# A change to a kernel

A Trainium2 kernel in Tile. Each change is traced through the code before it is run; then its result is given, and at the end why.

## The inputs

From the reference program:

~~~python
D_MODEL = 1024
BATCH = 1
SEQ = 1024
DEPTH = 1
DEC_BATCH = 8
DEC_SEQ = 1
PAST_LEN = 4096
PAGE_SIZE = 128
N_HEADS_A = 8
HEAD_DIM_A = 64
D_ATTN = N_HEADS_A * HEAD_DIM_A
DILATED_PATTERNS = ((128, 1), (512, 4), (2048, 16))
MAX_WINDOW = 2048
NUM_BUCKETS = 32
MAX_DISTANCE = 2048
N_HEADS_B = 16
HEAD_DIM_B = 64
D_INNER = N_HEADS_B * HEAD_DIM_B
N_SSM_GROUPS = 2
HEADS_PER_GROUP = N_HEADS_B // N_SSM_GROUPS
D_STATE = 128
CONV_WIDTH = 4
SSD_CHUNK = 128
D_XBC = D_INNER + 2 * N_SSM_GROUPS * D_STATE
D_MIX = D_ATTN + D_INNER
D_IN_PROJ = 3 * D_ATTN + D_INNER + D_XBC + N_HEADS_B
N_MEM = 256
N_HEADS_X = 4
HEAD_DIM_X = D_MODEL // N_HEADS_X
D_FF = ((8 * D_MODEL // 3 + 127) // 128) * 128
EPS = 1e-6
NEG_INF = -1e30
kernel_name = "hymba_dilated_ssd_macaron_step"
~~~

The reference program's inputs, by name, type and shape:

~~~text
x_prompt: float32 [1, 1024, 1024]
x_sample: float32 [8, 1, 1024]
cache_win_k: float32 [1, 8, 2048, 8, 64]
cache_win_v: float32 [1, 8, 2048, 8, 64]
cache_conv: float32 [1, 8, 3, 1536]
state_ssm: float32 [1, 8, 16, 64, 128]
cache_mem_k: float32 [1, 8, 256, 4, 256]
cache_mem_v: float32 [1, 8, 256, 4, 256]
mem_prompt: float32 [1, 256, 1024]
rel_bias: float32 [32, 8]
g_ffn1: float32 [1, 1024]
w1_gate: float32 [1, 1024, 2816]
w1_up: float32 [1, 1024, 2816]
w1_down: float32 [1, 2816, 1024]
g_mix: float32 [1, 1024]
w_in: float32 [1, 1024, 4112]
conv_w: float32 [1, 4, 1536]
conv_b: float32 [1, 1536]
dt_bias: float32 [1, 16]
a_log: float32 [1, 16]
d_skip: float32 [1, 16]
g_ssm: float32 [1, 1024]
w_out: float32 [1, 1536, 1024]
g_mem: float32 [1, 1024]
w_ck: float32 [1, 1024, 1024]
w_cv: float32 [1, 1024, 1024]
g_cross: float32 [1, 1024]
w_cq: float32 [1, 1024, 1024]
w_co: float32 [1, 1024, 1024]
g_ffn2: float32 [1, 1024]
w2_gate: float32 [1, 1024, 2816]
w2_up: float32 [1, 1024, 2816]
w2_down: float32 [1, 2816, 1024]
g_final: float32 [1024]
~~~

## The kernel

This version passes the check below. Parts that the changes do not touch are left out, as marked.

~~~python
import math
from contextlib import ExitStack, nullcontext
import numpy as np
import concourse.bass as bass
import concourse.tile as tile
from concourse import mybir
from concourse._compat import with_exitstack
F32 = mybir.dt.float32
F32R = mybir.dt.float32r
I32 = mybir.dt.int32
AF = mybir.ActivationFunctionType
OP = mybir.AluOpType
# ... lines 13 to 16 left out
T = SEQ + NDEC
DM = 1024
DFF = 2816
KD = DM // 128
EPS = 1e-6
NEG = -1e30
TGS = ((0, 344), (344, 344), (688, 344))
NTT = SEQ // 128
PA = 388
GR = ((0, PA), (PA, PA), (2 * PA, T - 2 * PA))
# ... lines 27 to 29 left out
FACTOR_ENG = "PPPPDDPPPPPPDP"
SQUARE_ENG = "DAAAAAADAAA"
WEIGHT_DVE = "0600075424654875"
ROWS = ("g_ffn1", "g_mix", "g_cross", "g_ffn2", "g_mem", "g_ssm", "conv_b", "conv_w", "g_final")
# ... lines 34 to 38 left out
def _shape_constants():
# ... lines 40 to 50 left out
    row = np.arange(128)
    heads = ((row % 8)[:, None] == (np.arange(512) // 64)[None]) & (row % 32 < 16)[:, None]
    tok = np.where(row % 32 < 16, row % 32 // 8 * 4 + row // 32, -1)
    tokens = np.stack([tok, row // 8], 1)[:, :, None] == np.arange(8)
# ... lines 55 to 58 left out
def tile_step(ctx, tc, a, o):
# ... lines 60 to 67 left out
    st = {}
    def phase(es, side="left", **pools):
        for key, bufs in pools.items():
# ... lines 71 to 75 left out
        tag, bufs = (("x1", 4), ("x1", 4), ("x2", 2), ("x3", 2))[k // 2]
        return xp.tile([128, T], dt, name=name, tag=tag, bufs=bufs)
    def H(tag, name, dt=F32):
        return st["hp"].tile([128, 1040], dt, name=name, tag=tag, bufs=3)
    def tmp(name, tag=None, shape=(128, 344), dt=F32, bufs=None):
        return st["tp"].tile(list(shape), dt, name=name, tag=tag or name, bufs=bufs)
    def ring(tag, bufs, width):
        return lambda n=344: tp.tile([128, width], F32, name=tag, tag=tag, bufs=bufs)[:, :n]
    sq_, acc_, g1_, u1_ = ring("tu", 4, PA), ring("ts", 3, PA), ring("tg", 2, PA), ring("tv", 2, 344)
    ip = sq_(128).bitcast(I32)
    nc.gpsimd.iota(ip, pattern=[[1, 128]], base=0, channel_multiplier=-1)
    ident = cp.tile([128, 128], F32, name="ident")
    nc.vector.tensor_scalar(ident, ip, 0.0, None, op0=OP.is_equal)
    triu = cp.tile([128, 128], F32, name="triu")
    nc.vector.tensor_scalar(triu, ip, 0.0, None, op0=OP.is_ge)
    one_d = cp.tile([128, 1], F32, name="one_d")
    nc.vector.memset(one_d, 1.0 / DM)
    one_g = cp.tile([128, 1], F32, name="one_g")
    nc.vector.memset(one_g, 1.0 / 512)
    pp = pool(name="psum", bufs=1, space=PSUM)
    def PD(name="pd"):
        return pp.tile([128, 512], F32, name=name, tag="d", bufs=3)
    def PT(name="pt"):
        return pp.tile([128, 4, 128], F32, name=name, tag="t", bufs=2)
    def PO(name="po"):
        return pp.tile([128, 512], F32, name=name, tag="o", bufs=1)
    pair = ExitStack()
    def banks(shape, bufs):
        pair.close()
        st["n"] = st.get("n", 0) + 1
        st["pair"] = pair.enter_context(tc.tile_pool(name=f"pair{st['n']}", bufs=bufs, space=PSUM, reuse_waits="tile"))
        st["shape"], st["bufs"] = shape, bufs
    def PS(name="ps"):
        return st["pair"].tile(list(st["shape"]), F32, name=name, tag="s", bufs=st["bufs"])
    ctx.push(pair)
    banks((128, 512), 2)
    flat = lambda p: p.rearrange("p a b -> p (a b)")
    cols = {name: i * 8 for i, name in enumerate(ROWS[:6])}
    cols["g_final"] = 108
    vin = sq_(128)[:116]
    nc.scalar.dma_start(vin, a["rows"])
    gv = cp.tile([128, 116], F32, name="gv")
    pv = PT("pv")
    nc.tensor.transpose(pv[:, 0, :116], vin, ident[:116, :116])
    nc.vector.tensor_copy(gv, pv[:, 0, :116])
    def gain(name, k):
        c = cols[name] + k
        return gv[:, c:c + 1]
    def rstd(out, ms):
        pn, n = out.shape
        v, y, w = (cp.tile([128, 12], F32, name=nm, tag=nm, bufs=4)[:pn, :n] for nm in ("rs_v", "rs_y", "rs_w"))
        nc.vector.tensor_scalar(v, ms, EPS, None, op0=OP.add)
        nc.vector.tensor_scalar(w.bitcast(I32), v.bitcast(I32), 1, None, op0=OP.logical_shift_right)
        nc.vector.tensor_scalar(y.bitcast(I32), w.bitcast(I32), -1.0, float(0x5f3759df), op0=OP.mult, op1=OP.add)
        for i in range(3):
            nc.vector.scalar_tensor_tensor(w, y, -0.5, y, op0=OP.mult, op1=OP.mult)
            nc.vector.tensor_mul(w, w, v)
            nc.vector.scalar_tensor_tensor(out if i == 2 else y, w, 1.5, y, op0=OP.add, op1=OP.mult)
    def rstd_start(acc, one):
        n = acc.shape[1]
        parts = -(-n // 128)
        w = -(-n // parts)
        pf = flat(PT("prow"))
        for j in range(parts):
            q = min(j * w, n - w)
            nc.tensor.matmul(pf[:w, 500 + j:501 + j], acc[:, q:q + w], one, start=True, stop=True)
        c = cp.tile([128, 4], F32, name="rs_c", tag="rs_c", bufs=4)
        rstd(c[:w, :parts], pf[:w, 500:500 + parts])
        def finish():
            pf = flat(PT("prow"))
            for j in range(parts):
                q = min(j * w, n - w)
                nc.tensor.transpose(pf[:, q:q + w], c[:w, j:j + 1].to_broadcast([w, 128]), ident[:w, :w])
            return pf[:, :n]
        return finish
    def rstd_row(acc, one):
        return rstd_start(acc, one)()
    def stats(groups, acc, sq):
        return {"groups": groups, "acc": [acc(n) for _, n in groups], "sq": sq,
                "r": rp.tile([128, T], F32, name="r", tag="r")}
    def norm(g, **kw):
        return {"g": g, "xh": [A(f"xh{k}") for k in range(KD)], "xl": [A(f"xl{k}") for k in range(KD)], **kw}
    def nstat(N, x, k, ti, eng=nc.gpsimd):
        t0, n = N["groups"][ti]
        s = slice(t0, t0 + n)
        acc = N["acc"][ti]
        q = N["sq"](n) if k else acc
        nc.scalar.activation(q, x[k][:, s], AF.Square)
        if k:
            N["add", ti] = (nc.vector if k == KD - 1 else eng).tensor_add(acc, acc, q).ins
        if k == KD - 1:
            row = rstd_start(acc, one_d)
            N["row", ti] = lambda: nc.scalar.copy(N["r"][:, s], row())
            if not N.get("later"):
                N["row", ti]()
    def nsplit(N, x, k, s):
        g, h, l = gain(N["g"], k), N["xh"][k][:, s], N["xl"][k][:, s]
        nc.scalar.activation(h, x[k][:, s], AF.Copy, scale=g)
        nc.vector.scalar_tensor_tensor(l, x[k][:, s], g, h.bitcast(F32), op0=OP.mult, op1=OP.subtract)
    def wt(name, dt):
        return wp.tile([128, 1024], dt, name=name, tag="w", bufs=4)
    def wload(src, dve=0, dst=None):
        raw = wp.tile([128, 1040], F32, name="wr", tag="wr", bufs=2)
        w = src.shape[1] * (src.shape[2] if len(src.shape) == 3 else 1)
        d = raw[:, :w]
        if len(src.shape) == 3:
            d = d.rearrange("p (k c) -> p k c", c=src.shape[2])
        nc.sync.dma_start(d, src)
        hi, lo = dst or (wt(nm, F32R) for nm in ("wh", "wl"))
        nc.scalar.copy(hi[:, :w], raw[:, :w])
        cut = dve * w // 8
        for e, q in ((nc.vector, slice(0, cut)), (nc.gpsimd, slice(cut, w))):
            if q.start < q.stop:
                e.tensor_sub(lo[:, q], raw[:, q], hi[:, q].bitcast(F32))
        return hi, lo
    def blk(W, k, n=128):
        return W[0][:, k * n:(k + 1) * n], W[1][:, k * n:(k + 1) * n]
    def dense(ps, prods):
        last, i = len(prods) * 3 - 1, 0
        for (wh, wl), (h, l) in prods:
            for w, v in ((wh, h), (wh, l), (wl, h)):
                nc.tensor.matmul(ps, w, v, start=i == 0, stop=i == last)
                i += 1
    def cols_of(w, c, n=128):
        return w.rearrange("(k p) n -> p k n", p=128)[:, :, c:c + n]
    P0, P1, R = (slice(t0, t0 + n) for t0, n in GR)
    NR = GR[2][1]
    MATS = ("B11", "B21", "B22", "T2", "T3", "T1", "T4")
    def pair_of(q, name, n):
        return tuple(q.tile([128, n], F32R, name=name + i) for i in "hl")
    def put(dst, src, eng):
        nc.scalar.copy(dst[0], src)
        eng.tensor_sub(dst[1], src, dst[0].bitcast(F32))
    def factors(es, side, F, names):
        phase(es, side, fr=1)
        for nm in names:
            n, w = (KD, NR) if nm == "R" else (KD // 2, PA)
            F[nm] = [pair_of(st["fr"], f"{nm}{k}", w) for k in range(n)]
# ... lines 214 to 240 stand in the diff
            normed(b, x, g, r, k, R)
            put(F["R"][k], b, nc.gpsimd if k % 2 else nc.vector)
    SUMS = {"S1": ("A21", "A22", OP.add), "S2": ("S1", "A11", OP.subtract), "S3": ("A11", "A21", OP.subtract),
            "S4": ("A12", "S2", OP.subtract)}
    def two(n):
        t = wt("fw", F32R)
        return t[:, :n], t[:, n:2 * n]
    def split(hl, src, like=lambda t: t):
        hi, lo = like(hl[0]), like(hl[1])
        st["turn"] = not st.get("turn")
        nc.scalar.copy(hi, src)
        (nc.vector if st["turn"] else nc.gpsimd).tensor_sub(lo, src, hi.bitcast(F32))
        return hl
    def raw_(src):
        t = wp.tile([128, 1040], F32, name="fraw", tag="wr", bufs=2)[:, :1024]
        st["load"] = nc.sync.dma_start(t if len(src.shape) == 2 else t.rearrange("p (k c) -> p k c", c=src.shape[2]), src).ins
        return t
    def three(ps, w, j, v, start, stop):
        js = slice(j * 128, (j + 1) * 128)
        for i, (l, m) in enumerate(((w[0], v[0]), (w[0], v[1]), (w[1], v[0]))):
            nc.tensor.matmul(ps, l[:, js], m, start=bool(start and not i), stop=bool(stop and i == 2), skip_group_check=True)
    ORDER = (("A11", 0, "B11", True), ("S2", 1, "T2", False), ("A12", 0, "B21", False), ("S3", 1, "T3", False),
# ... lines 263 to 269 stand in the diff
            if not m:
                return wt("fs", F32)
            if not held:
                held.append(rp.tile([128, T], F32, name="fs", tag="r"))
            return held[0]
        sets = [[PD("fb") for _ in range(3)] + [PO("fb")], [flat(PT("fb")) for _ in range(2)] + [PS("fb"), PS("fb")]]
        cut = lambda p: p[:, :2 * NR].rearrange("p (i t) -> p i t", t=NR)
        sets = [([p[:, :PA] for p in q[:3]], cut(q[3])) for q in sets]
        for bk, _ in sets:
            h = F["B11"][0][0]
            nc.tensor.matmul(bk[1], h[:, :128], h, start=True, stop=True, skip_group_check=True)
        def bank_set():
            st["set"] = not st.get("set")
            return sets[st["set"]]
        def add_up(name, t, at):
            p, q, op = SUMS[name]
            t[name] = dst = at
            nc.vector.tensor_tensor(dst, t[p], t[q], op=op)
            return dst
        def gate_up(m):
            q = m % 2
            g_, u_ = raw_(cols_of(wg, m * 128)), raw_(cols_of(wu, m * 128))
            t = {"A11": g_[:, :512], "A12": g_[:, 512:], "A21": u_[:, :512], "A22": u_[:, 512:]}
            bk, rb = bank_set()
            b1, b2, b3 = bk
            sums = sums_of(m)
            e = {}
            def mat(name):
                if name == "S2":
                    add_up("S1", t, sums[:, :512])
                if name in SUMS and name not in t:
                    add_up(name, t, sums[:, :512] if name == "S3" else sums[:, 512:1024])
                return split(two(512), t[name])
            def rest(name, w):
                i = name in ("A21", "A22")
                first, last = name in ("A11", "A22"), name in ("A12", "A21")
                for j in range(4):
                    three(rb[:, int(i)], w, j, F["R"][j + (4 if name in ("A12", "A22") else 0)], first and j == 0, last and j == 3)
            def rest_end():
                gr, hr = u1_(NR), u1_(NR)
                nc.scalar.activation(gr, rb[:, 0], AF.Silu)
                nc.vector.scalar_tensor_tensor(hr, rb[:, 1], 0.5, gr, op0=OP.mult, op1=OP.mult)
                put(Hd["R"][q], hr, nc.vector)
            def evac(name):
                if name == "A11":
                    nc.scalar.copy(b2, b1)
                elif name == "S2":
                    e["U2"] = acc_(PA)
                    nc.scalar.copy(e["U2"], b2)
                elif name == "A12":
                    e["g0"] = g1_(PA)
                    nc.scalar.activation(e["g0"], b1, AF.Silu)
                elif name == "S3":
                    e["U3"] = acc_(PA)
                    nc.scalar.copy(e["U3"], b2)
                elif name == "S1":
                    e["u1"] = sq_(PA)
                    nc.vector.tensor_add(e["u1"], b3, e["U3"])
                elif name == "S4":
                    g1, u1 = g1_(PA), e["u1"]
                    nc.vector.tensor_add(g1, b3, e["U2"])
                    nc.scalar.activation(g1, g1, AF.Silu)
                    nc.vector.scalar_tensor_tensor(u1, u1, 0.5, g1, op0=OP.mult, op1=OP.mult)
                    if Hd["plain"]:
                        put(Hd["B22" if q else "B12"], u1, nc.vector)
                    elif q:
                        b12, t1 = Hd["b"]
                        nc.vector.tensor_sub(t1, u1, t1)
                        put(Hd["T2"], t1, nc.vector)
                        put(Hd["B22"], u1, nc.gpsimd)
                        nc.vector.tensor_sub(b12, u1, b12)
                        put(Hd["T3"], b12, nc.gpsimd)
                elif name == "A22":
                    u0, u1 = sq_(PA), e["u1"]
                    nc.vector.scalar_tensor_tensor(u0, b2, 0.5, e["g0"], op0=OP.mult, op1=OP.mult)
                    put(Hd["B21" if q else "B11"], u0, nc.vector)
                    if Hd["plain"]:
                        pass
                    elif q:
                        t2 = Hd["b"][1]
                        nc.vector.tensor_sub(u0, u0, t2)
                        put(Hd["T4"], u0, nc.gpsimd)
                    else:
                        nc.vector.tensor_sub(u0, u1, u0)
                        put(Hd["T1"], u0, nc.gpsimd)
                        Hd["b"] = (u1, u0)
            late = m == 0
            early = {}
            for name, b, f, first in ORDER:
                if late and name == "A21":
                    continue
                if name == "S3":
                    early["S1"] = mat("S1")
                w = early.pop(name, None) or mat(name)
                if f:
                    for j in range(4):
                        three(bk[b], w, j, F[f][j], first and j == 0, j == 3)
                if f:
                    evac(name)
# ... lines 369 to 374 stand in the diff
        def down(m0):
            ra, rb_ = (raw_(wd[m * 128:(m + 1) * 128]) for m in (m0, m0 + 1))
            sums = sums_of(1)
            twice = lambda t: t.rearrange("p (i c) -> p i c", i=2)
            for c in range(2):
                cs = slice(c * 256, (c + 1) * 256)
                wa, wb = twice(ra)[:, :, cs], twice(rb_)[:, :, cs]
                t = {"A11": wa[:, 0], "A21": wa[:, 1], "A12": wb[:, 0], "A22": wb[:, 1]}
                W = {}
                def pair(names, src):
                    hi, lo = split(two(512), src, twice if len(src.shape) == 3 else (lambda x: x))
                    for i, name in enumerate(names):
                        W[name] = hi[:, i * 256:(i + 1) * 256], lo[:, i * 256:(i + 1) * 256]
                def need(name):
                    if name in W:
                        return
                    if name in ("A11", "A21"):
                        pair(("A11", "A21"), wa)
                    elif name in ("A12", "A22"):
                        pair(("A12", "A22"), wb)
                    else:
                        i = 0 if name in ("S1", "S2") else 2
                        for j, nm in enumerate((("S1", "S2"), ("S3", "S4"))[i // 2]):
                            add_up(nm, t, sums[:, (i + j) * 256:(i + j + 1) * 256])
                        pair(("S1", "S2") if i == 0 else ("S3", "S4"), sums[:, i * 256:(i + 2) * 256])
                U = []
                for u in range(2):
                    bk, r2 = bank_set()
                    U.append({"b": bk, "x": (x[2 * c + u], x[2 * c + u + 4]), "r": r2, "j": u})
                def evac(name, e):
                    b1, b2, b3 = e["b"]
                    xa, xb = e["x"]
                    add = nc.vector.tensor_add
                    if name == "A11":
                        nc.scalar.copy(b2, b1)
                    elif name == "S2":
                        add(xa[:, P1], xa[:, P1], b2)
                    elif name == "A12":
                        add(xa[:, P0], xa[:, P0], b1)
                    elif name == "S3":
                        add(xb[:, P1], xb[:, P1], b2)
                    elif name == "S1":
                        add(xb[:, P1], xb[:, P1], b3)
                    elif name == "S4":
                        add(xa[:, P1], xa[:, P1], b3)
                    elif name == "A22":
                        add(xb[:, P0], xb[:, P0], b2)
                def evac_r(name, e):
                    xa, xb = e["x"]
                    if name == "A12":
                        nc.vector.tensor_add(xa[:, R], xa[:, R], e["r"][:, 0])
                    elif name == "A22":
                        nc.vector.tensor_add(xb[:, R], xb[:, R], e["r"][:, 1])
                for name, b, f, first in (ORDER[i] for i in (0, 7, 4, 1, 2, 3, 5, 6)):
                    need(name)
                    w = W[name]
                    if f:
                        for e in U:
                            three(e["b"][b], w, e["j"], Hd[f], first, True)
                            evac(name, e)
                    if name[0] == "A":
                        i, k = int(name in ("A21", "A22")), int(name in ("A12", "A22"))
# ... lines 437 to 439 left out
        def down_last(m0):
            W = {}
            for i in range(2):
                t = raw_(wd[(m0 + i) * 128:(m0 + i + 1) * 128])
                for h, raw in enumerate((t[:, :512], t[:, 512:])):
                    W[i, h] = tuple(st["lw"].tile([128, 512], F32R, name=f"lw{j}", tag=f"lw{j}", bufs=4) for j in "hl")
                    put(W[i, h], raw, nc.gpsimd)
            for ti, (t0, n) in enumerate(GR):
                s = slice(t0, t0 + n)
                V = Hd["R"] if ti == 2 else (Hd[("B11", "B12")[ti]], Hd[("B21", "B22")[ti]])
                for b in range(KD):
# ... lines 451 to 453 left out
                    fin(b, ti)
        last = DFF // 128 - 2
        for m in range(0, DFF // 128, 2):
            for nm in MATS if m < last else ("B11", "B12", "B21", "B22"):
                Hd[nm] = tuple(hid(nm + i, F32R) for i in "hl")
            Hd["R"] = [tuple(st["fh"].tile([128, NR], F32R, name="hR" + i, tag="hR", bufs=4) for i in "hl") for _ in range(2)]
            Hd["plain"] = m == last
            for i in range(2):
                with nullcontext():
                    gate_up(m + i)
                if mid:
                    mid(m + i)
# ... lines 466 to 468 left out
            else:
                turn()
# ... lines 471 to 491 left out
    F = factors(pr_, "right", {}, MATS[:3] + ("R",))
    phase(sx, "right", sx=1)
    x = [X(k, f"x{k}") for k in range(KD)]
    r = rp.tile([128, T], F32, name="r", tag="r")
    msq, rc = (cp.tile([128, 11], F32, name=nm) for nm in ("msq", "rc"))
# ... lines 497 to 505 left out
    def w_next(i):
        if i < KD:
            src = cols_of(w_ck, i * 128)
        else:
            h, c = i % 2, (i - KD) // 2 * 256
            src = w_cv[h * 512:(h + 1) * 512].rearrange("(k p) n -> p k n", p=128)[:, :, c:c + 256]
        queue.append(wload(src, int(WEIGHT_DVE[i])))
# ... lines 513 to 516 left out
    def mem_t():
        for c in range(4):
            p = PT("pmt")
# ... lines 520 to 522 left out
            for j in range(2):
                k, src = c * 2 + j, flat(p)[:, j * 256:(j + 1) * 256]
                nc.scalar.activation(mTh(k), src, AF.Copy, scale=gain("g_mem", k))
                nc.vector.scalar_tensor_tensor(mTl(k), src, gain("g_mem", k), mTh(k).bitcast(F32), op0=OP.mult, op1=OP.subtract)
    def square(xt, i):
# ... lines 528 to 530 left out
        else:
            nc.vector.tensor_tensor_reduce(jk[:n], xt, xt, 1.0 / DM, 0.0, OP.mult, OP.add, msq[:n, i:i + 1])
    def rows_in():
        rstd(rc, msq)
        for dst, t0, t1 in ((mrow, 9, 11), (r, 0, 4), (r, 4, 8), (r, 8, 9)):
            p, w = flat(PT("prow")), 0
# ... lines 537 to 540 left out
            at = t0 * 128 if dst is r else 0
            nc.vector.tensor_copy(dst[:, at:at + w], p[:, :w])
    def mem_k(m):
        W = queue.pop(0)
        p = PD("pmk")
        dense(p[:, :256], [(blk(W, k), (mTh(k), mTl(k))) for k in range(KD)])
# ... lines 547 to 549 left out
        p = PT("pmkt")
# ... lines 551 to 553 left out
        nc.scalar.copy(mkt, flat(p)[:, :256])
        nc.sync.dma_start(o[6][0, 0].rearrange("(t p) h d -> p t (h d)", p=128)[:, :, m * 128:(m + 1) * 128],
                          mkt.rearrange("p (t d) -> p t d", d=128))
    def mem_v(i, ps):
        q4, h = i // 2, i % 2
        W = queue.pop(0)
        for t in range(2):
            for k in range(4):
                (wh_, wl_), kk = blk(W, k, 256), h * 4 + k
                mh_, ml_ = mTh(kk)[:, t * 128:(t + 1) * 128], mTl(kk)[:, t * 128:(t + 1) * 128]
                for c, (l_, r_) in enumerate(((mh_, wh_), (mh_, wl_), (ml_, wh_))):
                    nc.tensor.matmul(ps[t][:, :256], l_, r_, start=kk + c == 0, stop=kk == KD - 1 and c == 2)
# ... lines 566 to 575 left out
    def x_in(t0, t1):
        s = slice(t0 * 128, min(t1 * 128, T))
        w = s.stop - s.start
        tiles = [(t, xin[t].shape[0], xin[t]) for t in range(t0, t1)]
        for k in range(KD):
# ... lines 581 to 583 left out
            if k % 2:
                nc.scalar.copy(x[k][:, s], p[:, :w])
            else:
                nc.vector.tensor_copy(x[k][:, s], p[:, :w])
    def prep(k):
        ts = [sq_(PA) for _ in range(4)] if k % 2 else [acc_(PA), acc_(PA), acc_(PA), g1_(PA)]
        b11, b12, b21, b22 = ts
        for b, i, s in ((b11, k, P0), (b12, k, P1), (b21, k + 4, P0), (b22, k + 4, P1)):
            normed(b, x, "g_ffn1", r, i, s)
        eng = lambda i: nc.vector if FACTOR_ENG[i + 7 * (k % 2)] == "D" else nc.gpsimd
        put(F["B11"][k], b11, eng(0))
        put(F["B21"][k], b21, eng(1))
        nc.vector.tensor_sub(b11, b12, b11)
        put(F["B22"][k], b22, eng(2))
        nc.vector.tensor_sub(b12, b22, b12)
        nc.vector.tensor_sub(b22, b22, b11)
        put(F["T1"][k], b11, eng(3))
        put(F["T2"][k], b22, eng(4))
        nc.vector.tensor_sub(b21, b21, b22)
        put(F["T3"][k], b12, eng(5))
        put(F["T4"][k], b21, eng(6))
# ... lines 605 to 615 left out
    def bias_in(i):
# ... lines 617 to 620 left out
        def rest():
            p = flat(PT("prb"))
            nc.tensor.matmul(p[:nr, :n], wm, hot, start=True, stop=True)
            rb = stage()[:nr, :n]
            nc.scalar.copy(rb, p[:nr, :n])
# ... lines 626 to 629 left out
    for e in START:
# ... lines 631 to 633 left out
        elif e == "t":
            mem_t()
        elif e == "l":
# ... lines 637 to 639 left out
        elif e == "w":
            w_next(nw)
            nw += 1
        elif e == "h":
            bs.append(bias_in(nb))
            nb += 1
        elif e == "b":
            bs.pop(0)()
        elif e == "x":
            x_in(*groups.pop(0))
        elif e == "R":
            rows_in()
        elif e == "f":
            sx.close()
            factors(pr_, "right", F, MATS[3:])
        elif e == "k":
            mem_k(nk)
            nk += 1
        elif e == "v":
# ... lines 659 to 662 left out
        elif e in "0123":
            prep(int(e))
        elif e == "r":
            prep_r(F, x, "g_ffn1", r)
# ... lines 667 to 669 left out
    def mid1(m):
        if m == 3:
            with tc.issue_after(st["load"]):
                nc.sync.dma_start(o[10][0, :, 0:2], a["cache_conv"][0, :, 1:3])
        if m >= 4 and m % 2 == 0 and m < 20:
            h = m // 2 - 2
            with tc.issue_after(st["load"]):
# ... lines 677 to 679 left out
    def turn1():
# ... lines 681 to 683 left out
        M.update(norm("g_mix", **stats(GR, sq_, g1_)))
    def fin1(b, ti):
        t0, n = GR[ti]
        nsplit(M, x, b, slice(t0, t0 + n))
        nstat(M, x, b, ti)
        if ti == 2:
            nc.sync.dma_start(x_scr[b * 128:(b + 1) * 128], x[b])
    ffn(x, F, a["w1_gate"][0], a["w1_up"][0], a["w1_down"][0], fin1, turn1, mid1)
# ... lines 692 to 704 left out
    def proj(N, W, evac, name="pj", banks=None):
        for ti, (t0, n) in enumerate(TGS):
            s = slice(t0, t0 + n)
            p = banks[ti] if banks else PD(name)
            dense(p[:, :n], [(blk(W, k), (N["xh"][k][:, s], N["xl"][k][:, s])) for k in range(KD)])
# ... lines 710 to 713 left out
    def qkv(hp):
        tag = "hb" if hp % 2 else "ha"
        q32, k32, v32 = (H(tag, nm)[:, :T] for nm in ("q32", "k32", "v32"))
# ... lines 717 to 721 left out
        pd8 = PT("pd8")
        for i, v in enumerate((q32, k32, v32)):
            nc.tensor.transpose(pd8[:8, i], v[:, SEQ:T], ident)
        for i, n in ((0, 2), (2, 1)):
            c8 = acc_()[:8, :n * 128]
            nc.vector.tensor_copy(c8, flat(pd8)[:8, i * 128:(i + n) * 128])
# ... lines 728 to 731 left out
    def conv_block(m):
# ... lines 733 to 737 left out
        def ev(p, s, n):
# ... lines 739 to 743 left out
            nc.scalar.copy(tail, raw[:, SEQ:SEQ + 11])
            cv = tq.tile([128, SEQ], F32, name="cv", tag="cv", bufs=1)
            nc.scalar.activation(cv, raw[:, 3:3 + SEQ], AF.Identity, scale=hw(3), bias=hv[:, gg, 0, mi:mi + 1])
            for i in range(3):
                nc.vector.scalar_tensor_tensor(cv, raw[:, i:i + SEQ], hw(i), cv, op0=OP.mult, op1=OP.add)
            th = raw[:, 3:3 + SEQ]
            nc.scalar.activation(th, cv, AF.Tanh)
            nc.vector.scalar_tensor_tensor(cv, th, 1.0, cv, op0=OP.add, op1=OP.mult)
            nc.sync.dma_start(xbc_scr[m * 128:(m + 1) * 128], cv)
            def rows():
# ... lines 754 to 756 left out
                nc.scalar.copy(cvo, q[:11, :128])
                nc.sync.dma_start(o[4][0, 0][:, m * 128:(m + 1) * 128], cvo[0:3])
                nc.sync.dma_start(o[10][0, :, 2, m * 128:(m + 1) * 128], cvo[3:11])
            late.append(rows)
        proj(M, W, ev, "pxbc")
    def z_block(m, tag=sq_):
        W = wload(cols_of(w_in, 1536 + m * 128))
        def ev(p, s, n):
# ... lines 765 to 767 left out
            nc.vector.scalar_tensor_tensor(th, th, 1.0, p, op0=OP.add, op1=OP.mult)
# ... lines 769 to 773 left out
    wdt = pq.tile([128, KD, 16], F32, name="wdt")
    nc.sync.dma_start(wdt, cols_of(w_in, 4096, 16))
    wdg = pq.tile([128, KD, 32], F32, name="wdg")
    nc.vector.memset(wdg, 0.0)
    for k in range(KD):
# ... lines 779 to 790 left out
    nc.vector.tensor_reduce(fold, ident.rearrange("p (i h) -> p h i", h=16), mybir.AxisListType.X, OP.add)
    for t0, n in TGS:
        s = slice(t0, t0 + n)
        p = PD("pdt")
        for k in range(KD):
# ... lines 796 to 798 left out
    pdt = flat(PT("pdtt"))
# ... lines 800 to 812 left out
    nc.vector.tensor_scalar(u_, e_, 2.0, None, op0=OP.add)
# ... lines 814 to 817 left out
    for m in range(17, 1, -2):
        nc.vector.scalar_tensor_tensor(w_, w_, 1.0 / m, u_, op0=OP.add, op1=OP.mult)
    nc.vector.scalar_tensor_tensor(w_, w_, 1.0, e_, op0=OP.add, op1=OP.mult)
    nc.vector.tensor_scalar(dtk, dtk, 0.0, None, op0=OP.max)
    nc.vector.scalar_tensor_tensor(dtk, w_, 2.0, dtk, op0=OP.mult, op1=OP.add)
# ... lines 823 to 826 left out
    pc = PT("pcs")
# ... lines 828 to 836 left out
    p = PT("pdd")
# ... lines 838 to 847 left out
    at = ExitStack()
    phase(at, tq=1)
    tq = st["tq"]
    SL = lambda name, bufs, dt=F32: tq.tile([128, 1024], dt, name=name, tag=name, bufs=bufs)
    def attention(hp, q32, k32, v32):
        vv = tq.tile([128, 8, 2, 2, 64], F32R, name="vv", tag="vv", bufs=1)
        for i, (v, out) in enumerate(((k32, o[2]), (v32, o[3]))):
            for hf in range(2):
                p = PT("pkv")
                for j in range(4):
                    nc.tensor.transpose(p[:, j], v[:, (hf * 4 + j) * 128:(hf * 4 + j + 1) * 128], ident)
                for u in range(2):
                    c = hf * 4 + u * 2
                    sg = sq_()[:, :256]
                    nc.scalar.copy(sg, p[:, u * 2:u * 2 + 2])
                    dst = out[0, 0].rearrange("(t p) h d -> p t (h d)", p=128)[:, c:c + 2, hp * 128:(hp + 1) * 128]
                    nc.sync.dma_start(dst, sg.rearrange("p (t d) -> p t d", d=128))
                    if i:
                        s4 = sg.rearrange("p (c e d) -> p c e d", c=2, e=2)
                        nc.scalar.copy(vv[:, c:c + 2, :, 0], s4)
                        nc.vector.tensor_sub(vv[:, c:c + 2, :, 1], s4, vv[:, c:c + 2, :, 0].bitcast(F32))
        for e in range(2):
# ... lines 870 to 873 left out
            nc.scalar.copy(qs[own, P_], q32[own, P_])
            nc.vector.tensor_sub(qs[lo_, P_], q32[own, P_], qs[own, P_].bitcast(F32))
            nc.scalar.copy(k1[own, P_], k32[own, P_])
            nc.vector.tensor_sub(k1[lo_, P_], k32[own, P_], k1[own, P_].bitcast(F32))
            nc.scalar.copy(k2[lo_, P_], k32[own, P_])
# ... lines 879 to 883 left out
            for b in range(NTT):
# ... lines 885 to 893 left out
                nm = tmp("nm", shape=(128, 1), bufs=4)
                nc.vector.tensor_tensor_reduce(pr[:, :w], ps[:, :w], U[:, 896 - b * 128:1024], -1.0, 3e38, OP.add, OP.min, nm)
                sm = tmp("sm", shape=(128, 1), bufs=4)
                nc.scalar.activation(pr[:, :w], pr[:, :w], AF.Exp, scale=-1.0, bias=nm, accum_out=sm)
# ... lines 898 to 903 left out
                for c in range(0, b + 1, 4):
                    n = min(4, b + 1 - c)
                    tt = tq.tile([128, 4, 2, 128], F32R, name="tt", tag="tt", bufs=2)
                    tts.append(tt)
                    p = PT("ptr")
                    for j in range(n):
                        nc.tensor.transpose(p[:, j], pr[:, (c + j) * 128:(c + j + 1) * 128], ident)
                    nc.scalar.copy(tt[:, :n, 0], p[:, :n])
# ... lines 912 to 917 left out
                if b % 2:
                    og = acc_()[:64, :256].rearrange("p (b t) -> p b t", b=2)
                    nc.scalar.copy(og, po[64:, :, 0])
# ... lines 921 to 925 left out
    for hp in range(4):
        attention(hp, *heads[hp])
        for f in FILL[hp]:
            if isinstance(f, str):
                heads[int(f[1])] = qkv(int(f[1]))
            elif f < 100:
# ... lines 932 to 947 left out
    nc.vector.tensor_reduce(sd, qk8[:8, :512].rearrange("b (h d) -> b h d", d=64), mybir.AxisListType.X, OP.add)
# ... lines 949 to 954 left out
    for b in range(NDEC):
# ... lines 956 to 963 left out
        nc.vector.tensor_reduce(sc[:, 0, b * 8:b * 8 + 8], hd(k0), mybir.AxisListType.X, OP.add)
        nc.vector.tensor_reduce(sc[:, 1:3, b * 8:b * 8 + 8], k12.rearrange("p (j h d) -> p j h d", j=2, d=64),
                                mybir.AxisListType.X, OP.add)
# ... lines 967 to 970 left out
    p = flat(PT("psc"))
# ... lines 972 to 974 left out
    nc.vector.scalar_tensor_tensor(S64[:, 384:385], S64[:, 384:385], math.log(3.0), bdec[:, 384:385], op0=OP.add, op1=OP.add)
# ... lines 976 to 983 left out
    p = PT("ppz")
# ... lines 985 to 994 left out
    p = PT("pgs")
# ... lines 996 to 1012 left out
    def pod_end():
# ... lines 1014 to 1017 left out
        p = PT("pod2")
# ... lines 1019 to 1037 left out
    def ssd(g, c):
# ... lines 1039 to 1056 left out
        p = PT("pcb")
# ... lines 1058 to 1062 left out
        nc.scalar.copy(btk, p[:, 1])
# ... lines 1064 to 1066 left out
        p = PT("pxt")
# ... lines 1068 to 1071 left out
        for u in range(2):
            h4 = slice(g * 8 + u * 4, g * 8 + u * 4 + 4)
            xdt = g1_(256)
            nc.vector.tensor_mul(v8(xdt, 64), v8(flat(p)[:, u * 256:(u + 1) * 256], 64), b64(dtk[:, c, h4], 4))
# ... lines 1076 to 1078 left out
            xd.append(xdt)
        py = PO("py")
# ... lines 1081 to 1088 left out
        for j in range(4):
            m = 4 * g + j
            nc.vector.scalar_tensor_tensor(xc[m][:, ck], xc[m][:, ck], dsk[:, m:m + 1], py[:, j * 128:(j + 1) * 128],
                                           op0=OP.mult, op1=OP.add)
# ... lines 1093 to 1096 left out
        else:
            nc.scalar.copy(hn, pst)
        hst[g] = hn
    def state_out(g):
        p = PT("phs")
# ... lines 1102 to 1104 left out
        nc.scalar.copy(sg, p)
        st["late"] = nc.sync.dma_start(o[5][0, 0, g * 8:g * 8 + 8].rearrange("(j e) p n -> (e p) j n", e=2), sg).ins
    def gate(g, ti):
# ... lines 1108 to 1110 left out
        for u in range(2):
# ... lines 1112 to 1118 left out
            zs.append(zt)
# ... lines 1120 to 1122 left out
        late.append(lambda: nc.scalar.copy(rg[g][:, s], rstd_row(acc, one_g)))
# ... lines 1124 to 1134 left out
    def dec_conv(g):
# ... lines 1136 to 1139 left out
        pf = flat(PT("pcc"))
        for m in range(6):
            nc.tensor.transpose(pf[:, m * 24:(m + 1) * 24], cc_[:, m * 128:(m + 1) * 128], ident[:24, :24])
        nc.vector.tensor_copy(cct.rearrange("p m b i -> p (m b i)"), pf[:, :144])
# ... lines 1144 to 1151 left out
        nc.vector.scalar_tensor_tensor(xd, ct, 1.0, xd, op0=OP.add, op1=OP.mult)
        nc.vector.tensor_mul(dtx[g], xd[:, 0:4], ddb[:, 0, g * 4:g * 4 + 4])
        p = PT("pbc")
# ... lines 1155 to 1157 left out
        nc.vector.tensor_copy(bcT, flat(p)[:8, :256])
        nc.sync.dma_start(bc_scr[g], bcT)
    def dec_ssm(g, b0):
        sv = H("hb", "sv")[:, :1024].rearrange("p (b j n) -> p b j n", b=2, n=128)
        hs = slice(g * 8, g * 8 + 8)
        for u in range(2):
# ... lines 1164 to 1173 left out
            nc.vector.tensor_reduce(yd[g][:, :, b], t1, mybir.AxisListType.X, OP.add)
# ... lines 1175 to 1229 left out
    big = lambda nm: sp.tile([128, T], F32R, name=nm, tag="bc4", bufs=4)
    rg[1] = big("rg1").bitcast(F32)
    gates = {0: (0, 0), 1: (0, 1), 2: (0, 2), 5: (1, 0), 7: (1, 1)}
    for c in range(NTT):
# ... lines 1234 to 1241 left out
        if c == 1:
            oh, ol = [], []
            for k in range(4):
# ... lines 1245 to 1247 left out
                nc.scalar.copy(h_, ot)
                nc.vector.tensor_sub(l_, ot, h_.bitcast(F32))
                oh.append(h_)
                ol.append(l_)
# ... lines 1252 to 1261 left out
    x = [None] * KD
# ... lines 1263 to 1265 left out
    for m in range(4, 8):
        yh[m], yl[m] = (H(tag, nm, F32R)[:, :T] if m < 7 else big(nm) for nm, tag in (("yh", "ha"), ("yl", "hb")))
    for ti in range(3):
# ... lines 1269 to 1274 left out
    N = norm("g_cross", **stats(TGS, acc_, sq_))
    for m in range(KD):
        W = wload(w_out[1024:].rearrange("(k p) n -> p k n", p=128)[:, :, m * 128:(m + 1) * 128])
        for ti, (t0, n) in enumerate(TGS):
# ... lines 1279 to 1284 left out
            nstat(N, x, m, ti)
        nc.sync.dma_start(x2_scr[m * 128:(m + 1) * 128], x[m])
    for ti in range(3):
        for m in range(KD):
            nsplit(N, x, m, slice(TGS[ti][0], sum(TGS[ti])))
# ... lines 1290 to 1292 left out
    r = N["r"]
# ... lines 1294 to 1297 left out
    acts = [None] * KD
# ... lines 1299 to 1302 left out
    nc.vector.tensor_reduce(fold, ident.rearrange("p (g j) -> p j g", j=32)[:, :8], mybir.AxisListType.X, OP.add)
    def cross_q(h):
        q32[h] = [H(tag, "q32")[:, :T] for tag in ("ha", "hb")]
        cqd = cq.tile([8, 256], F32, name="cqd", tag="cqd", bufs=2)
        for d in range(2):
# ... lines 1308 to 1311 left out
            proj(N, W, ev, "pcq", [PS("pcq"), st["pair"].tile([128, 512], F32, name="pcq", tag="q", bufs=1), PO("pcq")] if h + 1 == d else None)
# ... lines 1313 to 1318 left out
            late.append(rows)
        if h == 3:
            flush()
    def cross_dec(h):
# ... lines 1323 to 1327 left out
        for b0 in (0, 4):
            qb = cq.tile([128, 4, 256], F32, name="cqb", tag="cqb", bufs=1)
            nc.sync.dma_start(qb, bass.AP(tensor=cq_scr.tensor, offset=cq_scr[h, b0].offset, ap=[[0, 128], [1, 1024]]))
            for mt in range(2):
                kt = cached(a["cache_mem_k"], b0, mt)
                for b in range(4):
                    nc.vector.tensor_tensor_reduce(kt[:, b], kt[:, b], qb[:, b], 1.0, 0.0, OP.mult, OP.add,
# ... lines 1335 to 1340 left out
        pf = flat(p)[:8, :256]
        nc.vector.tensor_reduce(nm8[:, 0:1], pf, mybir.AxisListType.X, OP.max)
        nc.vector.tensor_scalar(nm8[:, 0:1], nm8[:, 0:1], -1.0, None, op0=OP.mult)
        nc.scalar.activation(S8, pf, AF.Exp, bias=nm8[:, 0:1], accum_out=nm8[:, 1:2])
# ... lines 1345 to 1352 left out
        pof = flat(st["pair"].tile([128, 4, 128], F32, name="cpod", tag="q", bufs=1))
# ... lines 1354 to 1368 left out
        else:
            for d in range(2):
                h_, l_ = (t[:, SEQ:T] for t in acts[2 * h + d])
                nc.scalar.copy(h_, p[:, d, :8])
                nc.vector.tensor_sub(l_, p[:, d, :8], h_.bitcast(F32))
    def cross_att(h):
# ... lines 1375 to 1379 left out
        for src in (mkr, mvr):
            hh = cq.tile([128, 2, 256], F32R, name="mh", tag="mh", bufs=4)
            ll = cq.tile([128, 2, 256], F32R, name="ml", tag="mh", bufs=4)
            nc.scalar.copy(hh, src)
            nc.vector.tensor_sub(ll, src, hh.bitcast(F32))
            hl_.append((hh, ll))
        (mkh, mkl), (mvh, mvl) = hl_
        for hf in range(2):
            qh, ql = (cq.tile([128, 2, 512], F32R, name=nm, tag="qs", bufs=2) for nm in ("qh", "ql"))
            cs = slice(hf * 512, (hf + 1) * 512)
            for d in range(2):
                nc.scalar.copy(qh[:, d], q32[h][d][:, cs])
                nc.vector.tensor_sub(ql[:, d], q32[h][d][:, cs], qh[:, d].bitcast(F32))
            pr = X(4, "cpr")[:, :1024].rearrange("p (j m) -> p j m", m=256)
            for tt in range(2):
# ... lines 1395 to 1402 left out
                nm = tmp("cnm", shape=(128, 2), bufs=4)
                nc.vector.tensor_reduce(nm, ps, mybir.AxisListType.X, OP.max)
                nc.vector.tensor_scalar(nm, nm, -1.0, None, op0=OP.mult)
                sm = tmp("csm", shape=(128, 2), bufs=4)
                for u in range(2):
                    nc.scalar.activation(pr[:, tt * 2 + u], ps[:, u], AF.Exp, bias=nm[:, u:u + 1], accum_out=sm[:, u:u + 1])
# ... lines 1409 to 1411 left out
            th = (X(0, "cth", F32R) if h < 2 else H("ha", "cth", F32R))[:, :1024].rearrange("p (m t) -> p m t", t=512)
            tl = (X(1, "ctl", F32R) if h < 2 else H("hb", "ctl", F32R))[:, :1024].rearrange("p (m t) -> p m t", t=512)
            for mt in range(2):
                p = PT("pct")
                for j in range(4):
                    nc.tensor.transpose(p[:, j], pr[:, j, mt * 128:(mt + 1) * 128], ident)
                nc.scalar.copy(th[:, mt], flat(p))
                nc.vector.tensor_sub(tl[:, mt], flat(p), th[:, mt].bitcast(F32))
            for d in range(2):
                po = PO("cpo")
                i = 0
                for mt in range(2):
                    ds = slice(d * 128, (d + 1) * 128)
                    for l_, r_ in ((mvh, th), (mvh, tl), (mvl, th)):
                        nc.tensor.matmul(po, l_[:, mt, ds], r_[:, mt], start=i == 0, stop=i == 5)
                        i += 1
                if h < 2:
                    og = cq.tile([128, 512], F32, name="cog", tag="cog", bufs=2)
                    nc.scalar.copy(og, po)
                    row = h * 256 + d * 128
                    nc.sync.dma_start(co_scr[row:row + 128, cs], og)
                else:
                    h_, l_ = (t[:, cs] for t in acts[2 * h + d])
                    nc.scalar.copy(h_, po)
                    nc.vector.tensor_sub(l_, po, h_.bitcast(F32))
    def cross_in(k):
        ot = wp.tile([128, 1040], F32, name="cot", tag="wr", bufs=2)[:, :T]
        nc.sync.dma_start(ot, co_scr[k * 128:(k + 1) * 128])
        acts[k] = h_, l_ = A("coh"), A("col")
        nc.scalar.copy(h_, ot)
        nc.vector.tensor_sub(l_, ot, h_.bitcast(F32))
    cross_q(0)
    cross_q(1)
    cross_att(0)
    cross_dec(0)
    cross_q(2)
    cross_att(1)
    cross_dec(1)
    cross_q(3)
    for k in range(4):
        cross_in(k)
    acts[4:] = [(A("coh"), A("col")) for _ in range(4)]
    cross_dec(2)
    cross_att(2)
    cross_dec(3)
    cross_att(3)
    banks((128, 512), 2)
    cc.close()
    hx.close()
    ph, pl, pr_ = ExitStack(), ExitStack(), ExitStack()
    phase(ph, fh=1)
    F = factors(pl, "left", {}, MATS[:3])
    x = [None] * KD
    N = stats(GR, acc_, sq_)
    wco = lambda half, m: w_co[half * 512:half * 512 + 512].rearrange("(k p) n -> p k n", p=128)[:, :, m * 128:(m + 1) * 128]
    for m in range(KD):
        x[m] = X(m, f"x{m}")
        nc.sync.dma_start(x[m], x2_scr[m * 128:(m + 1) * 128])
        W = wload(wco(0, m))
        for t0, n in TGS:
            s = slice(t0, t0 + n)
# ... lines 1473 to 1478 stand in the diff
        for m in range(KD):
            if not ti:
                t = A("cw")
                W[m] = wload(wco(1, m), dst=(t[:, :512], t[:, 512:1024]))
# ... lines 1483 to 1496 stand in the diff
        pl.close()
        pr_.close()
        phase(yx, "right", lw=1)
        st["tp"] = st["lw"]
        st["sqs"] = st["lw"].tile([128, T], F32, name="fsq")
    def fin2(b, ti):
        t0, n = GR[ti]
        s = slice(t0, t0 + n)
        acc = st["sqs"][:, s]
        q = st["lw"].tile([128, PA], F32, name="fq", tag="fq", bufs=3)[:, :n] if b else acc
        nc.scalar.activation(q, x[b][:, s], AF.Square)
        if b:
            (nc.vector if ti == 2 else nc.gpsimd).tensor_add(acc, acc, q)
        nc.scalar.activation(x[b][:, s], x[b][:, s], AF.Copy, scale=gain("g_final", b))
        if b == KD - 1:
            if ti:
                emit(ti - 1)
            fr[ti] = final_rstd(ti)
            if ti == 2:
                emit(ti)
    def blocks(ti):
        return [(t, slice(t * 128, min(t * 128 + 128, T))) for t in range(ti * 3, ti * 3 + 3)]
    def final_rstd(ti):
        pf = PO("pfs")
        for j, (t, tk) in enumerate(blocks(ti)):
            nc.tensor.matmul(pf[:tk.stop - tk.start, j:j + 1], st["sqs"][:, tk], one_d, start=True, stop=True)
        f = tmp("fr", shape=(128, 4), bufs=3)
        full = 3 if ti < 2 else 2
        rstd(f[:, :full], pf[:, :full])
        if full < 3:
            rstd(f[:NDEC, 2:3], pf[:NDEC, 2:3])
        return f
    def emit(ti):
        for j, (t, tk) in enumerate(blocks(ti)):
            w = tk.stop - tk.start
            yt = st["lw"].tile([128, DM], F32, name="yt", tag="yt", bufs=4)
            if w < 128:
                ps = [PD("pfl") for _ in range(2)]
            elif j % 2:
                ps = [flat(PT("pfn")) for _ in range(2)]
            else:
                ps = [PS("pf") for _ in range(2)]
            for k in range(KD):
                nc.tensor.transpose(ps[k // 4][:w, k % 4 * 128:k % 4 * 128 + 128], x[k][:, tk], ident)
# ... lines 1541 to 1547 stand in the diff
        'mem_prompt', 'rel_bias', 'g_ffn1', 'w1_gate', 'w1_up', 'w1_down', 'g_mix', 'w_in', 'conv_w', 'conv_b',
        'dt_bias', 'a_log', 'd_skip', 'g_ssm', 'w_out', 'g_mem', 'w_ck', 'w_cv', 'g_cross', 'w_cq', 'w_co', 'g_ffn2',
        'w2_gate', 'w2_up', 'w2_down', 'g_final']
_OUTS = [((1, 1024, 1024), 'float32'), ((8, 1, 1024), 'float32'), ((1, 1, 1024, 8, 64), 'float32'),
         ((1, 1, 1024, 8, 64), 'float32'), ((1, 1, 3, 1536), 'float32'), ((1, 1, 16, 64, 128), 'float32'),
         ((1, 1, 256, 4, 256), 'float32'), ((1, 1, 256, 4, 256), 'float32'), ((1, 8, 1, 8, 64), 'float32'),
         ((1, 8, 1, 8, 64), 'float32'), ((1, 8, 3, 1536), 'float32'), ((1, 8, 16, 64, 128), 'float32')]
def kernel(**inputs):
    import concourse.bacc as _bacc
    from concourse.bass_utils import run_bass_kernel_spmd as _run
    nc = _bacc.Bacc("TRN2", target_bir_lowering=False, num_devices=1)
    arrays, aps = {}, {}
    given = {name: inputs[name] for name in _INS}
    given["rows"] = np.concatenate([np.asarray(given.pop(name)).reshape(-1, 128) for name in ROWS])
    given.update(_shape_constants())
    for name, v in given.items():
        v = np.ascontiguousarray(v)
        arrays[f"in_{name}_dram"] = v
        aps[name] = nc.dram_tensor(f"in_{name}_dram", v.shape, mybir.dt.from_np(v.dtype), kind="ExternalInput").ap()
    outs = []
    for i, (shape, dtype) in enumerate(_OUTS):
        outs.append(nc.dram_tensor(f"out_{i}_dram", shape, mybir.dt.from_np(np.dtype(dtype)), kind="ExternalOutput").ap())
    with tile.TileContext(nc, schedule_with_timeline_sim=True) as tc:
        tile_step(tc, aps, outs)
    r = _run(nc, [arrays], core_ids=[0])
    return tuple(r.results[0][f"out_{i}_dram"] for i in range(len(_OUTS)))
~~~

## The check

Each version is built for the chip and then run in the instruction-level simulator with its race detector on. The run must end, and the outputs must be finite and agree with the reference within bounds. A version can fail by a data race, a semaphore race, a deadlock, NaN or inf, wrong values, a read of memory that it has not written, or a refusal by the build. The simulator fills memory that was never written with NaN and refuses most reads of bytes that still belong to an earlier tile. Tile gives a tile its slot at its first write; tiles of one tag take their slots in the order in which the code first writes them, while other ready work may be reordered; a deadlock over slots is found when the kernel is built. The race detector takes semaphore waits and drains, with what follows from them, as order. Queue order serves between TensorE's matmuls and transposes, except in the row-tile case below; on another engine it does not order a compute instruction's write after an earlier compute instruction's read, whatever the distance. It also counts as data races, when nothing orders them, two engines on one PSUM bank and 32-partition quadrant, reads included; two matmuls from different row tiles of one tiling mode into one bank and quadrant; and two Pool instructions in which different Q7 cores both read or both write the same 16 partitions, the cores being counted from each operand's start partition. A wait on an engine's compute instruction covers its earlier compute instructions. Most reads of SBUF or PSUM bytes last written under another tensor's name are refused, padding included.

## Change 1, to the kernel above

~~~diff
--- before.py
+++ after.py
@@ -214,27 +214,6 @@
         return F
     def normed(out, x, g, r, k, s):
         nc.vector.scalar_tensor_tensor(out, x[k][:, s], gain(g, k), r[:, s], op0=OP.mult, op1=OP.mult)
-    def prep_p0(F, x, g, r):
-        F["b"] = []
-        for k in range(KD):
-            b = hid("pb")
-            normed(b, x, g, r, k, P0)
-            put(F["B11" if k < 4 else "B21"][k % 4], b, nc.gpsimd if k % 2 else nc.vector)
-            F["b"].append(b)
-    def prep_p1(F, x, g, r):
-        for k in range(KD // 2):
-            b11, b21, b12, b22 = F["b"][k], F["b"][k + 4], hid("pb"), hid("pb")
-            normed(b12, x, g, r, k, P1)
-            nc.gpsimd.tensor_sub(b11, b12, b11)
-            normed(b22, x, g, r, k + 4, P1)
-            put(F["B22"][k], b22, nc.gpsimd)
-            nc.vector.tensor_sub(b12, b22, b12)
-            nc.vector.tensor_sub(b22, b22, b11)
-            put(F["T1"][k], b11, nc.gpsimd)
-            put(F["T2"][k], b22, nc.vector)
-            nc.vector.tensor_sub(b21, b21, b22)
-            put(F["T3"][k], b12, nc.vector)
-            put(F["T4"][k], b21, nc.gpsimd)
     def prep_r(F, x, g, r):
         for k in range(KD):
             b = u1_(NR)
@@ -263,7 +242,7 @@
              ("S1", 2, "T1", True), ("S4", 2, "B22", False), ("A22", 1, "T4", False), ("A21", None, None, False))
     def hid(name, dt=F32):
         return st["fh"].tile([128, PA], dt, name=name, tag="hP", bufs=14)
-    def ffn(x, F, wg, wu, wd, fin, turn, mid=None):
+    def ffn(x, F, wg, wu, wd, fin, turn, mid=None, rest_in=None):
         Hd = {}
         held = []
         def sums_of(m):
@@ -369,6 +348,8 @@
                 if name[0] == "A" and not late:
                     rest(name, w)
             if late:
+                if rest_in:
+                    rest_in()
                 for name in ("A11", "A12", "A22", "A21"):
                     rest(name, mat(name))
             rest_end()
@@ -1473,6 +1454,23 @@
             p = PD("pco")
             dense(p[:, :n], [(blk(W, k), (acts[k][0][:, s], acts[k][1][:, s])) for k in range(4)])
             nc.vector.tensor_add(x[m][:, s], x[m][:, s], p[:, :n])
+    N["later"] = True
+    F["v"] = {}
+    def prep_p0(k):
+        b = F["v"]["B21" if k >= 4 else "T1", k % 4] = hid("pb")
+        normed(b, x, "g_ffn2", N["r"], k, P0)
+        put(F["B11" if k < 4 else "B21"][k % 4], b, nc.gpsimd if k % 2 else nc.vector)
+    def prep_p1(k):
+        v = F["v"]
+        b11, b21, b12, b22 = v["T1", k], v["B21", k], *((hid("pb"), hid("pb")) if k < 3 else (g1_(PA), g1_(PA)))
+        normed(b12, x, "g_ffn2", N["r"], k, P1)
+        normed(b22, x, "g_ffn2", N["r"], k + 4, P1)
+        nc.vector.tensor_sub(b11, b12, b11)
+        put(F["B22"][k], b22, nc.gpsimd)
+        nc.vector.tensor_sub(b12, b22, b12)
+        nc.vector.tensor_sub(b22, b22, b11)
+        nc.gpsimd.tensor_sub(b21, b21, b22)
+        v["T2", k], v["T3", k], v["T4", k] = b22, b12, b21
     W = {}
     for ti, (t0, n) in enumerate(GR):
         s = slice(t0, t0 + n)
@@ -1483,14 +1481,26 @@
             p = PD("pco")
             dense(p[:, :n], [(blk(W[m], k), (acts[4 + k][0][:, s], acts[4 + k][1][:, s])) for k in range(4)])
             nc.vector.tensor_add(x[m][:, s], x[m][:, s], p[:, :n])
-            nstat(N, x, m, ti, nc.vector if ti else nc.gpsimd)
+            nstat(N, x, m, ti)
+            if ti and not m:
+                N["row", ti - 1]()
+            if ti == 1 and m:
+                prep_p0(m - 1)
+            if ti == 2 and m:
+                if m == 1:
+                    prep_p0(KD - 1)
+                elif m % 2:
+                    prep_p1(m // 2 - 1)
+    prep_p1(3)
     mx0.close()
     r = N["r"]
     factors(pr_, "right", F, ("R",) + MATS[3:])
-    with tc.issue_after(N["add", 1]):
-        prep_p0(F, x, "g_ffn2", r)
-    prep_p1(F, x, "g_ffn2", r)
-    prep_r(F, x, "g_ffn2", r)
+    for nm, eng in (("T2", nc.vector), ("T1", nc.gpsimd), ("T3", nc.vector), ("T4", nc.gpsimd)):
+        for k in range(KD // 2):
+            put(F[nm][k], F["v"][nm, k], eng)
+    def rest2():
+        N["row", 2]()
+        prep_r(F, x, "g_ffn2", r)
     yx = ExitStack()
     fr = {}
     def turn2():
@@ -1541,7 +1551,7 @@
             nc.vector.tensor_scalar(yt[:w, :512], ps[0][:w], fr[ti][:w, j:j + 1], None, op0=OP.mult)
             nc.scalar.activation(yt[:w, 512:], ps[1][:w], AF.Copy, scale=fr[ti][:w, j:j + 1])
             nc.sync.dma_start(o[0][0, tk] if t < NTT else o[1][:, 0], yt[:w])
-    ffn(x, F, a["w2_gate"][0], a["w2_up"][0], a["w2_down"][0], fin2, turn2)
+    ffn(x, F, a["w2_gate"][0], a["w2_up"][0], a["w2_down"][0], fin2, turn2, rest_in=rest2)
     yx.close()
     ph.close()
 _INS = ['x_prompt', 'x_sample', 'cache_win_k', 'cache_win_v', 'cache_conv', 'state_ssm', 'cache_mem_k', 'cache_mem_v',
~~~

### Trace

**1. The diff, hunk by hunk.**
- The local `prep_p0`/`prep_p1` that took `(F, x, g, r)` go; `prep_r` stays (uses `u1_`, tag "tv", 2 slots).
- `ffn` gains `rest_in=None`.
- In `gate_up`, when `late` (m == 0), `rest_in()` runs before the four `rest(name, mat(name))`.
- `N["later"] = True`, a dict `F["v"]`, and new `prep_p0(k)`/`prep_p1(k)` using `hid("pb")` (tag "hP", 14 slots) and `g1_` (tag "tg", 2 slots).
- In the third loop, `nstat` uses its default engine; rows 0 and 1 finish one group late; the preparations are spread over `m`.
- After the loop come `prep_p1(3)`, then the `put`s of T2, T1, T3, T4; `issue_after` goes. `rest2` finishes row 2 and calls `prep_r`.
- The second `ffn` call passes `rest_in=rest2`.

**2. Do the old names have readers left?**
`F["b"]` was read only by the removed `prep_p1`. The first ffn uses its own `prep(k)`, and its call passes no `rest_in`, so `if rest_in:` is false there. `issue_after(N["add", 1])` carried a queue order only, while data dependencies come from the tile accesses. Nothing is left dangling in the printed lines.

**3. Which k get prepared, and is r written first?**
ti=0: m=7 runs `rstd_start` and stores `N["row", 0]`, not called because `later` is set. ti=1, m=0: `N["row", 0]()` writes r over P0 (0:388). m=1..7: `prep_p0(0..6)`, each reading `r[:, P0]`. ti=2, m=0: row 1 writes 388:776. m=1: `prep_p0(7)`. m=3, 5, 7: `prep_p1(0)`, `(1)`, `(2)`. After the loop: `prep_p1(3)`. All eight and all four run, each after the row it reads. In `nstat` the lambda keeps `s` and `row` of its own call, so the deferred rows write the right columns.

**4. Do the "hP" slots suffice?**
`prep_p0` takes 8 tiles, `prep_p1(0..2)` takes 2 each, 6 more: 14 of 14. k=3 takes two `g1_` tiles, 2 of 2. All stay live until the `put`s after `factors(pr_, "right", ...)`, which wait for no further hP or tg tile. `Hd` tiles, 7 × 2 = 14 at m=0, get their slots at their first writes in `evac`, after those reads. This holds.

**5. Are the T values the same as before?**
b11 := b12−b11 (T1). B22 is put from b22 before b22 changes. b12 := b22−b12 (T3). b22 := b22−b11 (T2). b21 := b21−b22 (T4). The keys `"T1"`, `"B21"` hold b11 and b21, and `v["T4", k] = b21`. B21 was put from b21 in `prep_p0`, before its overwrite. This is the removed block's algebra. The new `gpsimd.tensor_sub` has SBUF operands only, and an ordinary same-position elementwise form, which the GpSimd can do.

**6. Is r's row 2 ready for `prep_r`, and what does producing it need?**
`rest2` calls `N["row", 2]()`, that is `nc.scalar.copy(N["r"][:, s], row())`. Here `row` is `finish`, and it opens with `pf = flat(PT("prow"))`: a new PSUM tile of tag "t", whose pool entry reads `tag="t", bufs=2`. The c tile it reads has tag "rs_c", 4 slots, and is written already. So a "t" bank is wanted inside `gate_up(0)`. Who holds that tag there?

**7. The "t" tag inside ffn.**
`sets = [[PD("fb") ...] + [PO("fb")], [flat(PT("fb")) for _ in range(2)] + [PS("fb"), PS("fb")]]`. The second set is two PT tiles and two PS tiles. `tile()` takes no slot; the first write does. The warm-up loop writes `bk[1]` of both sets, so the second PT tile takes one "t" slot at the start. The first PT tile, `bk[0]`, is written only when set 1 is used. Does that come before `prow`?

**8. Which set does `gate_up(0)` of the second ffn get?**
`st["set"] = not st.get("set")`, index False or True. First ffn: from None, each pass over m calls `gate_up` twice, 2 toggles. Each `down` toggles 2 × 2 = 4. Every printed toggle count is even, so the flag ends False. `down_last` has three unseen lines; if they toggled once per (ti, b) it would be 3 × 8 = 24 times, even as well. The second ffn therefore starts by turning the flag True: `sets[1]`, the PT set. `b1` is the first PT tile, `b2` the second, `b3` a PS.
`ORDER[0]` is `("A11", 0, "B11", True)`: `three(bk[0], ...)` writes the first PT tile. That is the second "t" slot. It comes in code order before `if late: ... rest_in()`. So both slots are taken when `prow` is first written.

**9. Can either "t" slot come free for `prow`?**
A tile is released after all its accessors. The same two tiles serve `gate_up(2)`, `gate_up(4)` and so on, and one of the two units in every `down`. Their last accessor is far later in the second ffn. So `prow`'s transposes wait for those accessors.

**10. Could those accessors run ahead of `prow`?**
Reordering of ready work is possible, so the chain must close. `prow` → copy to `r[:, R]` → `normed(b, x, g, r, k, R)` → `F["R"]` → the late `rest` matmuls. Those matmuls read weight tiles from `two(512)`, that is `wt("fw")`, tag "w", 4 slots. In the late block `mat` is called for A11, A12, A22, A21: four tiles of tag "w", taken in code order before any of `gate_up(1)`. None is released until its `rest` matmuls have run, and each needs `F["R"]`. `gate_up(1)`'s first `split(two(512), ...)` then gets no slot, so `gate_up(2)`, and with it the later users of the PT tiles, cannot proceed. Further, `Hd["R"]` of tag "hR" has 4 slots, all for m=0 and 1, and `rest_end` of m=0 needs the same matmuls.
The circle closes: `prow` waits for a "t" slot, the slot waits for later `gate_up`/`down` accesses, these wait for "w" slots, and those wait for matmuls that read `F["R"]`, which waits for `prow`.

**11. Was this met before the change?**
Previously `nstat` finished every row inside its loop, before `ffn` wrote its fb tiles, and `prep_r` ran there too. In printed code no other PT is taken between the warm-up matmul and the last `down`: `mid1` issues only DMAs, and `final_rstd` uses `PO` after the banks are done with.

**12. Other places.**
The "r" tag: `sums_of(0)` returns a `wt("fs")`, and the held "r" tile is first written in `gate_up(1)`, after `prep_r`'s reads. x over R is read by `prep_r` before `evac_r` adds to it. `rs_c` holds at most a few tiles of 4. None adds a fault.

**13. Weighing.**
The one finding is the slot circle over tag "t", and it does not depend on schedule, because first writes of a tag follow code order. It rests on the even toggle count, which the printed lines give. The forecast is a deadlock over slots, found when the kernel is built.

Verdict before the run: it deadlocks (chance of passing: 5 in 100).

### Result

The version deadlocked.

~~~text
DeadlockException: Deadlock detected!
Tile prow_20126 (needed by I-20127, InstMatmult from kernel.py::148) is waiting for a slot of tag 't' of pool 'psum' (bufs=2); all of that tag's slots are held by fb_19968, fb_19969.
Tile fw_20233 (needed by I-20234, InstTensorCopy from kernel.py::230) is waiting for a slot of tag 'w' of pool 'weights' (bufs=4); all of that tag's slots are held by fw_20162, fw_20177, fw_20192, fw_20207.
Tile fraw_20427 (needed by I-20428, InstDMACopy from kernel.py::235) is waiting for a slot of tag 'wr' of pool 'weights' (bufs=2); all of that tag's slots are held by fraw_20228, fraw_20230.
Tile fs_20232 (needed by I-20261, InstTensorTensor from kernel.py::266) is waiting for a slot of tag 'r' of pool 'rows' (bufs=1); all of that tag's slots are held by r_18892.
If the tiles on a line above must be live at the same time, raise bufs= for their tag or give some of them another tag.
  line 1580, in kernel: with tile.TileContext(nc, schedule_with_timeline_sim=True) as tc:
~~~

## Trying a fix

Steps 6 to 10 found it: `prow_20126` wants tag 't' (bufs=2) while `fb_19968` and `fb_19969` hold both; `fw_20233`, `fraw_20427` and `fs_20232` wait behind it. Row 2 must finish before `ffn` fills all eight banks; only `prep_r` can stay in `rest2`.

~~~diff
--- before.py
+++ after.py
@@ -1499,6 +1499,6 @@
         for k in range(KD // 2):
             put(F[nm][k], F["v"][nm, k], eng)
+    N["row", 2]()
     def rest2():
-        N["row", 2]()
         prep_r(F, x, "g_ffn2", r)
     yx = ExitStack()
~~~

The call now precedes the warm-up matmul, so `prow` takes a 't' slot before either fb tile and gives it back after the copy into `r`. `prep_r` in `rest2` needs no PSUM: it uses two "tv" slots, then releases `r` for the held `fs` of `gate_up(1)`. The 14 hP and two tg tiles are freed by the `put`s. What remains is a fault that the deadlock hid, since the changed version has never run; that seems unlikely. Chance of passing: 88 in 100.

The patched version passed the check.

The run confirms that with row 2 finished ahead of `ffn` the slot circle is gone; the patched version was not run on a chip. It cures the fault and gives up only finishing row 2 inside `gate_up(0)`. What blocked `prow` was the two slots of tag "t", not eight full banks, and "only `prep_r` can stay in `rest2`" is too strong. In code order set 0's first and third tiles are still unwritten when `rest2` comes and hold no slot, so `finish` could take a tile of tag "d" there instead.

## Why change 1 failed

A tile keeps its slot until all its accessors are done. When all slots of a tag are held, a step that asks for one can therefore wait safely only if at least one of the holding tiles has no remaining accessor that depends on that step, be it through data or through another slot. The rule is Tile's, and the message shows it. Before the change, `nstat` finished row 2 in the loop, so the transposes had their slot and gave it back before `ffn` wrote its tiles.

On a chip. The build stops while the instructions are being ordered, so no program exists and nothing reaches a chip.

The trace in hindsight. Steps 6 to 10 decided it, and the message confirms the two tags of the circle. Step 13 overstates when it says that the printed lines give the even toggle count. Step 8 rests on left-out lines: which of `down` or `down_last` the first `ffn` runs, and how many toggles `down_last` makes, are not printed. It matters, because had `gate_up(0)` started on set 0, the first "t" tile would have been unwritten when `prow` came. The two held slots settle that doubt. Step 11 also leans on left-out lines of `mid1`, which the second `ffn` does not use.

To carry over. When a PSUM-using step is moved into a section that holds long-lived tiles of the same tag, count the slots already written there and ask whether their release depends on the moved step's own result.
